# A change to a kernel

A Trainium2 kernel in raw Bass. Each change is traced through the code before it is run; then its result is given, and at the end why.

## The inputs

From the reference program:

~~~python
D_MODEL = 1024
BATCH = 1
SEQ = 128
DEPTH = 2
DEC_BATCH = 1
DEC_SEQ = 128
PAST_LEN = 128
GRID_W = 64
N_EVEN = (DEPTH + 1) // 2
N_ODD = DEPTH // 2
A_W = D_MODEL // 2
DH_A = 64
H_A = A_W // DH_A
NA_KH = 8
NA_KW = 16
QCB = 16
KCB = 32
NCB = GRID_W // QCB
B_W = D_MODEL // 2
DK = 128
DV = 128
H_B = B_W // DK
CONV_K = 3
CHUNK = 64
MIX_W = A_W + B_W
IN_COLS = 3 * A_W + 4 * B_W + 4 * H_B
POOL_WINDOWS = (2, 4, 8, 16)
POOL_G = D_MODEL // len(POOL_WINDOWS)
D_FF = 7 * D_MODEL // 2
N_EXP = 8
TOP_K = 2
EPS = 1e-6
NEG_INF = -1e30
kernel_name = 'hybrid_diffusion_prefix_step'
_drawn_inputs = setup_inputs
def setup_inputs(seed: int = 0) -> dict:
    key = jax.random.key(seed)
    keys = iter(jax.random.split(key, 40))
    def nrm(shape, scale):
        return jax.random.normal(next(keys), shape, jnp.float32) * scale
    d = D_MODEL
    dt = jnp.exp(jax.random.uniform(next(keys), (N_EVEN, 2, H_B), jnp.float32, math.log(1e-3), math.log(1e-1)))
    a_log = jnp.log(jax.random.uniform(next(keys), (N_EVEN, 2, H_B), jnp.float32, 1.0, 16.0))
    return {
        'x_prompt': nrm((BATCH, SEQ, d), 1.0),
        'x_sample': nrm((DEC_BATCH, DEC_SEQ, d), 1.0),
        'cache_k_ctx': nrm((DEC_BATCH, N_EVEN, PAST_LEN, H_A, DH_A), 1.0),
        'cache_v_ctx': nrm((DEC_BATCH, N_EVEN, PAST_LEN, H_A, DH_A), 1.0),
        'state_delta': nrm((DEC_BATCH, N_EVEN, 2, H_B, DK, DV), 0.1),
        'c': nrm((DEC_BATCH, d), 1.0),
        'c_ctx': nrm((d,), 1.0),
        'w_mod': nrm((DEPTH, d, 6 * d), 0.5 * d ** -0.5),
        'b_mod': nrm((DEPTH, 6 * d), 0.02),
        'norm_g': 1.0 + nrm((DEPTH, 2, d), 0.1),
        'final_g': 1.0 + nrm((d,), 0.1),
        'w_in': nrm((N_EVEN, d, IN_COLS), d ** -0.5),
        'conv_w': nrm((N_EVEN, CONV_K, 3 * B_W), CONV_K ** -0.5),
        'a_log': a_log,
        'dt_bias': dt + jnp.log(-jnp.expm1(-dt)),
        'rpb': nrm((N_EVEN, H_A, 2 * NA_KH - 1, 2 * NA_KW - 1), 0.1),
        'o_gain': 1.0 + nrm((N_EVEN, DV), 0.1),
        'w_out': nrm((N_EVEN, MIX_W, d), MIX_W ** -0.5),
        'ffn_gate': nrm((N_EVEN, d, D_FF), d ** -0.5),
        'ffn_up': nrm((N_EVEN, d, D_FF), d ** -0.5),
        'ffn_down': nrm((N_EVEN, D_FF, d), D_FF ** -0.5),
        'pool_w': nrm((N_ODD, len(POOL_WINDOWS), POOL_G, POOL_G), POOL_G ** -0.5),
        'pool_scale': 1.0 + nrm((N_ODD, d), 0.1),
        'w_router': nrm((N_ODD, d, N_EXP), d ** -0.5),
        'moe_gate': nrm((N_ODD, N_EXP, d, D_FF), d ** -0.5),
        'moe_up': nrm((N_ODD, N_EXP, d, D_FF), d ** -0.5),
        'moe_down': nrm((N_ODD, N_EXP, D_FF, d), D_FF ** -0.5),
    }
def setup_inputs(seed=0):
    import zlib
    import numpy as np
    out = dict(_drawn_inputs(seed))
    spreads = {}
    factors = {'rpb': 32.299, 'o_gain': 3.639, 'cache_k_ctx': 3.035}
    for name, (base, spread) in spreads.items():
        noise = np.random.default_rng([zlib.crc32(name.encode()), seed]).standard_normal(out[name].shape)
        drawn = base * np.exp(spread * noise) if base else spread * noise
        out[name] = __import__('jax').numpy.asarray(drawn.astype(out[name].dtype))
    for name, factor in factors.items():
        out[name] = (out[name] * factor).astype(out[name].dtype)
    return out
~~~

## The kernel

This version passes the check below. Parts that the changes do not touch are left out, as marked.

~~~python
from contextlib import ExitStack
import concourse.bass as bass
from concourse import mybir
F32 = mybir.dt.float32
R32 = mybir.dt.float32r
I32 = mybir.dt.int32
U32 = mybir.dt.uint32
BF16 = mybir.dt.bfloat16
ALU = mybir.AluOpType
ACT = mybir.ActivationFunctionType
AX = mybir.AxisListType
P = 128
D = 1024
KT = D // P
NB = 2
H_A, DH_A, A_W = 8, 64, 512
H_B, DK, B_W = 4, 128, 512
GRID_W = 64
# ... lines 19 to 22 left out
NC = D_FF // 512
N_EXP = 8
# ... lines 25 to 29 left out
SPLIT = 3
# ... lines 31 to 38 left out
MOE = FFN + UNITS_E
TOK = 32
POS_G = (3, 2, 4, 2, 3, 3, 3, 2)
POS_RANK = (0, 7, 1, 6, 2, 3, 4, 5)
RANK_CAP = tuple(TOK * POS_G[POS_RANK.index(r)] for r in range(N_EXP))
G_SUM = tuple(sum(POS_G[:i]) for i in range(N_EXP + 1))
REGION = 3 * P
# ... lines 46 to 51 left out
PASS_CHUNKS = 2 * G_SUM[N_EXP]
# ... lines 53 to 58 left out
def part_at(i, phase, g):
    return 4 * G_SUM[i] + PHASES.index(phase) * POS_G[i] + g
def chunk_at(i, c, g):
    return 2 * G_SUM[i] + c * POS_G[i] + g
UNIT_OF = {unit_at(i, ph, u): (i, ph, u) for i in range(N_EXP) for ph in (*PHASES, "D0", "D1")
           for u in range(3 if ph == "D1" else 4)}
PARTS = [(i, ph, g) for i in range(N_EXP) for ph in PHASES for g in range(POS_G[i])]
COUNTED = []
# ... lines 67 to 69 left out
PASS_COUNTED = COUNTED[-1]
STORES = tuple(4 if g == 2 else 8 for g in POS_G)
STORE_SUM = tuple(sum(STORES[:i]) for i in range(N_EXP + 1))
# ... lines 73 to 75 left out
def splits(a, b):
    return [("split", i) for i in range(a, b)]
ORDER = (mods(0) + splits(0, WOUT) + mods(1) + mods(2) + splits(WOUT, WOUT + 2) + mods(3) + mods(4) + splits(WOUT + 2, MOE)
         + mods(5))
AT = {unit: n for n, unit in enumerate(ORDER)}
FFN_N = AT["split", FFN]
MOE_N = len(ORDER)
assert MOE_N % RAW == 0 and UNITS_E % RAW == 0 and FFN % SPLIT == 0 and MOE % SPLIT == 0
# ... lines 84 to 102 stand in the diff
    shape = list(ap.shape)
    shape.insert(axis, n)
    return ap.unsqueeze(axis).broadcast_to(shape)
def build(nc, x_prompt, x_sample, cache_k, cache_v, state0, c, c_ctx, w_mod, b_mod, norm_g, final_g,
          w_in, conv_w, a_log, dt_bias, rpb, o_gain, w_out, ffn_gate, ffn_up, ffn_down, pool_w,
          pool_scale, w_router, moe_gate, moe_up, moe_down,
          y_prompt, y_sample, new_k, new_v, new_state):
    top = ExitStack()
    with top:
# ... lines 112 to 114 left out
        rows_io = nc.dram_tensor("rows_io", (N_EXP * REGION, D), F32, kind="Internal").ap()
        gate_rows = nc.dram_tensor("gate_rows", (4, NB, D), F32, kind="Internal").ap()
        raw_full = [top.enter_context(nc.semaphore(f"raw_full{i}")) for i in range(RAW)]
        ps = top.enter_context(nc.psum_tensor("ps", [P, 8, 512], F32))
# ... lines 119 to 136 left out
        ones = sbuf(top, "ones", [P])
# ... lines 138 to 156 left out
        R = sbuf(mixer, "R", [16, P])
# ... lines 158 to 191 left out
        gate_bc = sbuf(tail, "gate_bc", [2, NB, D])
        tmp = sbuf(tail, "tmp", [NB, 512])
# ... lines 194 to 206 left out
        band = sbuf(tail, "band", [4, P])
# ... lines 208 to 212 left out
        yrow = sbuf(tail, "yrow", [D])
        xrow = sbuf(tail, "xrow", [D])
        finalg = sbuf(tail, "finalg", [D])
        hm = sbuf(tail, "hm", [4, 512])
        iota = sbuf(tail, "iota", [P])
        sup = sbuf(tail, "sup", [P])
        w_rt = sbuf(tail, "w_rt", [KT, 32])
        rt = sbuf(tail, "rt", [16, NB, N_EXP])
# ... lines 221 to 231 left out
        ffT0 = sbuf(tail, "ffT0", [4, 512])
        tail.close()
        ring = (*(flat2(ring_a[:, 2 * k:2 * k + 2].rearrange("p a j n -> p a (j n)")) for k in range(3)),
                ring_b[:, 0],
                *(flat2(raw[:, 2 * k:2 * k + 2].rearrange("p a j n -> p a (j n)")) for k in range(3)),
                ring_b[:, 1])
        ring_full = (s["ring0"], s["ring1"], s["ring2"], s["ring3"], raw_full[0], raw_full[2], raw_full[4], s["ring7"])
        ring_base = (0, 0, 0, 0, *[16 * (MOE_N // RAW)] * 3, 0)
        sgm = gate_bc[:, 0].rearrange("p b (h n) -> p (b h) n", n=512)
        ffT = (ffT0, xn1.rearrange("p b (h n) -> p (b h) n", n=512))
        counted_base = SPLIT + MOE
        hbase = NB * NC
# ... lines 244 to 250 stand in the diff
        mrow0 = M1[:, 0:4].rearrange("p a n -> p (a n)")
        mrow1 = CTa[:, 12:16].rearrange("p a n -> p (a n)")
        mrows = (mrow0, mrow1, mrow1, mrow0, mrow0, sg[:, 0])
        block = top.enter_context(nc.Block())
        def flat(t):
            return t.rearrange("p a b -> p (a b)")
        def load(sp, s0, slot, src):
            sp.wait_ge(s["lo_ready"], s0 - RAW + 1)
            sp.dma_start(raw[:, slot % RAW], src).then_inc(raw_full[slot % RAW], 16)
        def load_unit(sp, unit, src):
            n = AT[unit]
            if n >= RAW:
                kind, i = ORDER[n - RAW]
                sp.wait_ge(s["lo_ready" if kind == "split" else "mod_used"], i + 1)
# ... lines 265 to 268 left out
        def split_hi(act, i, slot, w, turn):
            act.wait_ge(raw_full[slot % RAW], 16 * turn)
            act.wait_ge(s["weights_used"], i + 1)
            nc.scalar.activation(w_hi[:, w % SPLIT], raw[:, slot % RAW], ACT.Copy).then_inc(s["hi_ready"], 1)
        def split_lo(dve, i, slot, w):
            dve.wait_ge(s["hi_ready"], i + 1)
            nc.vector.tensor_tensor(w_lo[:, w % SPLIT], raw[:, slot % RAW], w_hi[:, w % SPLIT].bitcast(F32),
                                    ALU.subtract).then_inc(s["lo_ready"], 1)
        def unit_hi(act, i):
            n = AT["split", i]
# ... lines 279 to 285 left out
        def multiply(pe, i, k, xh, xl, kt0, banks, start, stop, ready=None, done=False):
            pe.wait_ge(s["lo_ready"], i + 1)
            for b, bank in banks:
                cut = slice(b * P, b * P + P)
# ... lines 290 to 309 left out
            last.then_inc(s["weights_used"], 1)
        @block.sync
        def _(sp):
            for part, src in ((rowsA[0:8, :], c_ctx.rearrange("(k p) -> k p", p=P)),
# ... lines 314 to 318 left out
                sp.dma_start(part, src).then_inc(s["rows_loaded"], 16)
# ... lines 320 to 441 left out
            passes = nc.sync.value_load(npass[0:1, 0:1], min_val=1, max_val=3)
# ... lines 443 to 453 left out
        def _(pool):
            steps = [0]
            def step(ins):
                steps[0] += 1
                ins.then_inc(s["pool_step"], 1)
                pool.wait_ge(s["pool_step"], steps[0])
# ... lines 460 to 473 left out
            for r in range(NROW):
                cut = slice(r * GRID_W, (r + 1) * GRID_W)
# ... lines 476 to 497 left out
            nc.gpsimd.tensor_copy(attn[:, :, :], rep(sm[:, 8], 2, P)).then_inc(s["grep_ready"], 1)
# ... lines 499 to 522 left out
            for d in range(2):
                cut = LT.rearrange("p (b d h) n -> p b d h n", b=NB, d=2)[strips[1 - d], :, d, :, strips[d]]
# ... lines 525 to 530 left out
            pool.wait_ge(s["kdf_ready"], 1)
            pool.wait_ge(s["ktok_saved"], 1)
            for d in range(2):
                nc.gpsimd.tensor_tensor(CTa[:, 4 * d:4 * d + 4], b_ch[:, 8:10].rearrange("p a (c n) -> p (a c) n", n=P),
                                        rep(sm[:, 13, 4 * d:4 * d + 4], 2, P), ALU.mult).then_inc(s["kd_ready"], 1)
            def store_gates(n, first, count):
                pool.wait_ge(s["gate_rows_saved"], n)
                cut = slice(2 * (first % 2), 2 * (first % 2) + 2 * count)
                pool.dma_start(gate_rows[first:first + count].rearrange("i b (t p) -> t (i b) p", p=P), grow[0:KT, cut])\
                    .then_inc(s["gate_rows_stored"], 16)
                pool.wait_ge(s["gate_rows_stored"], 16 * n)
            def fetch_gate(i):
                for b in range(NB):
                    pool.dma_start(gate_bc[:, i % 2, b], gate_rows[i, b].partition_broadcast(P))\
                        .then_inc(s["gate_b" if i % 2 else "gate_a"], 16)
            store_gates(1, 0, 2)
            pool.wait_ge(s["qs_turned"], 1)
            fetch_gate(0)
            fetch_gate(1)
            pool.wait_ge(s["y_turned"], 2)
            pool.wait_ge(s["kv_stored"], 32)
            pool.wait_ge(s["state_stored"], 16)
# ... lines 553 to 564 left out
            nc.gpsimd.tensor_tensor(band[:, :, :], band[:, :, :], rep(ident[:, :], 1, 4), ALU.subtract).then_inc(s["band_ready"], 1)
# ... lines 566 to 572 left out
            step(nc.gpsimd.iota(keybase[:, :], pattern=[[-1, N_EXP]], base=N_EXP - 1, channel_multiplier=0,
                                allow_small_or_imprecise_dtypes=True))
            step(nc.gpsimd.memset(keybase[:, 0:1], 64.0 * P))
            for r in range(N_EXP):
                last = nc.gpsimd.memset(caps[:, r:r + 1], float(RANK_CAP[r]))
            step(last)
            nc.gpsimd.iota(iota[:, :], pattern=[[1, P]], base=0, channel_multiplier=0,
                           allow_small_or_imprecise_dtypes=True).then_inc(s["band_ready"], 1)
            pool.wait_ge(s["poolw_loaded"], 32)
            pool.wait_ge(s["scp_ready"], 2)
            for b, w in ((1, poolw1), (0, poolw0)):
                nc.gpsimd.tensor_tensor(w[:, :, :], poolw0[:, :, :], rep(scp[:, 2, :, b], 2, POOL_G), ALU.mult)\
                    .then_inc(s["poolw_scaled"], 1)
            store_gates(2, 2, 1)
            pool.wait_ge(s["x_updated"], 2)
            fetch_gate(2)
            pool.wait_ge(s["route_ready"], 1)
            pool.wait_ge(s["rows_cleared"], 16)
            for b in range(NB):
                pool.wait_ge(s["tokens_saved"], b + 1)
                for i in range(2):
                    nc.gpsimd.indirect_dma_start(rows_io[:, :], bass.IndirectOffsetOnAxis(ap=slot[:, i, b:b + 1], axis=0),
                                                 htok[:, b], None).then_inc(s["rows_sent"], 16)
            store_gates(3, 3, 1)
            pool.wait_ge(s["x_updated"], 4)
            fetch_gate(3)
            def fetch_rows(dst, i, b, name):
                nc.gpsimd.indirect_dma_start(dst, None, rows_io[:, :],
                                             bass.IndirectOffsetOnAxis(ap=kept[:, i, b:b + 1], axis=0)).then_inc(s[name], 16)
            pool.wait_ge(s["route_ready"], 2)
            passes = nc.gpsimd.value_load(npass[0:1, 0:1], min_val=1, max_val=3)
            pool.wait_ge(s["route_ready"], 3)
            pool.wait_ge(s["rows_kept"], passes)
            step(nc.gpsimd.tensor_tensor(flat2(rt[:, 12])[:, 8:14], flat2(rt[:, 12])[:, 8:14], ones[:, 0:6], ALU.mult))
# ... lines 607 to 615 stand in the diff
            def step(ins):
                steps[0] += 1
                ins.then_inc(s["act_step"], 1)
                act.wait_ge(s["act_step"], steps[0])
            def fetch(dst, src, name):
                act.dma_start(dst, src).then_inc(s[name], 16)
            act.wait_ge(s["rows_turned"], 1)
            nc.scalar.activation(csil[:, :], ps[:, 7, 0:16], ACT.Silu).then_inc(s["csil_ready"], 1)
            def copy_rows(g, bank):
                act.wait_ge(s["mod_used"], MOD_KT * (g + 1))
                nc.scalar.activation(mrows[g], ps[:, bank, :], ACT.Copy).then_inc(s["mod_rows_copied"], 1)
            def norm(i):
                xn = xn0 if i == 0 else xn1
                for b in range(NB):
                    if i == 0:
                        act.wait_ge(s["x_loaded"], 32)
                    else:
                        act.wait_ge(s["x_updated"], 2 * i - 1 + b)
                    step(nc.scalar.activation(xn[:, b], x[:, b], ACT.Square, accum_out=sumsq[:, b:b + 1]))
                    nc.scalar.activation(std[:, b:b + 1], sumsq[:, b:b + 1], ACT.Sqrt, scale=1.0 / D, bias=eps[:, 0:1])\
                        .then_inc(s["std_ready"], 1)
            def preload(func, i):
                nc.scalar.activation(junk[:, i:i + 1], eps[:, :], func)
            def modulate(m, i, hTf, hTh=None):
                for b in range(NB):
                    act.wait_ge(s["xn_turned"], 2 * m + b + 1)
# ... lines 642 to 645 left out
                    last.then_inc(s["hT_by_scalar"], 1)
                    if hTh is None:
                        continue
                    act.wait_ge(s["hT_by_scalar"], 2 * m + b + 1)
                    act.wait_ge(s["hT_by_vector"], 2 * m + b + 1)
                    nc.scalar.activation(hTh[:, :, b * P:b * P + P], hTf[:, :, b * P:b * P + P], ACT.Copy)\
                        .then_inc(s["h_hi_ready"], 1)
            norm(0)
            copy_rows(0, 0)
            act.wait_ge(s["scp_ready"], 1)
            modulate(0, 0, hTf0, hTh0)
            def copy_proj(i):
                kind, _ = WIN_ORDER[i]
                act.wait_ge(s["weights_used"], used(2 * i + 1))
# ... lines 660 to 668 left out
                nc.scalar.activation(out, src, ACT.Copy, scale=scale).then_inc(s["proj_saved"], 1)
# ... lines 670 to 675 left out
            act.wait_ge(s["soft_in"], 1)
            act.wait_ge(s["small_loaded"], 64)
# ... lines 678 to 680 left out
            nc.scalar.activation(sm[:, 4], sm[:, 3], ACT.Ln, bias=1.0).then_inc(s["softplus_l"], 1)
# ... lines 682 to 791 left out
            def save_gates(n, bank, first, count):
# ... lines 793 to 795 left out
                cut = slice(2 * (first % 2), 2 * (first % 2) + 2 * count)
# ... lines 797 to 813 left out
            act.wait_ge(s["state_stored"], 16)
# ... lines 815 to 817 left out
            act.dma_start(rows_io.rearrange("(p k) (h n) -> p (k h) n", p=P, n=512), rep(zeros, 1, 2 * REGION * N_EXP // P))\
                .then_inc(s["rows_cleared"], 16)
            def ffn_silu(i_gate):
                act.wait_ge(s["weights_used"], used(i_gate))
                for b in range(NB):
                    nc.scalar.activation(sg[:, b], ps[:, 2 * b, :], ACT.Silu).then_inc(s["silu_ready"], 1)
            def ffn_hidden(c):
                for b in range(NB):
                    act.wait_ge(s["h_turned"], NB * c + b + 1)
                    nc.scalar.activation(hcTh[:, :, b * P:b * P + P], ps[:, 2 * b + 1, :].rearrange("p (t n) -> p t n", n=P),
                                         ACT.Copy).then_inc(s["hc_hi"], 1)
# ... lines 829 to 845 left out
            for b in range(NB):
                act.wait_ge(s["pooled"], 2 * b + 2)
                nc.scalar.activation(hTf1[:, 4:8, b * P:b * P + P], ps[:, 1 - b].rearrange("p (t n) -> p t n", n=P), ACT.Copy)\
                    .then_inc(s["yp_by_scalar"], 1)
# ... lines 850 to 852 left out
            preload(ACT.Exp, 1)
            def save_tokens(b):
                act.wait_ge(s["htok_turned"], b + 1)
                nc.scalar.activation(htok[:, b], ps[:, 4 + 2 * b:6 + 2 * b, :], ACT.Copy).then_inc(s["tokens_saved"], 1)
            save_tokens(0)
            save_tokens(1)
            act.wait_ge(s["mask_ready"], 2)
            nc.scalar.activation(rt[:, 5, :, 1:2], rt[:, 5, :, 0:1], ACT.Exp).then_inc(s["route_exp"], 1)
            preload(ACT.Silu, 2)
            def save_rows(p, i):
                act.wait_ge(s["xg_turned"], N_EXP * p + i + 1)
                q, n = i % 2, TOK * POS_G[i]
                nc.scalar.activation(hTf1[:, :, q * P:q * P + n].rearrange("p (a c) n -> p a c n", c=4),
                                     ps[:, 6:8, :].rearrange("p a (c n) -> p a c n", n=P)[:, :, :, 0:n], ACT.Copy)\
                    .then_inc(s["xg_hi"], 1)
            def save_hidden(p, i, c):
                w = WIDTH[c]
                for g in range(POS_G[i]):
                    at = chunk_at(i, c, g)
                    act.wait_ge(s["h_turned"], hbase + PASS_CHUNKS * p + at + 1)
                    nc.scalar.activation(ffT[c][:, g, 0:w], ps[:, 6 + at % 2, 0:w], ACT.Copy).then_inc(s["hc_hi"], 1)
            def gate_silu(p, i, c):
                w = WIDTH[c]
                act.wait_ge(s["h_ready"], hbase + PASS_CHUNKS * p + chunk_at(i, c, 0))
                for g in range(POS_G[i]):
                    part = part_at(i, f"G{c}", g)
                    act.wait_ge(s["part_done"], PASS_PARTS * p + part + 1)
# ... lines 880 to 887 stand in the diff
                act.wait_ge(s["y_saved"], N_EXP * p + i + 2)
                rows_e = rows_io.rearrange("(e r) n -> e r n", r=REGION)
                for g in range(POS_G[i]):
                    row = TOK * POS_G[i] * p + TOK * g
                    if g == 2 and POS_G[i] == 3:
                        for j in range(4):
                            act.dma_start(rows_e[e, bass.ds(row, TOK), 256 * j:256 * j + 256],
                                          yrow[TOK * j:TOK * j + TOK, 512:768]).then_inc(s["rows_stored"], 16)
                        continue
                    for h in range(2):
                        j = 2 * (g % 2) + h
                        act.dma_start(rows_e[e, bass.ds(row, TOK), 512 * h:512 * h + 512],
                                      yrow[TOK * j:TOK * j + TOK, 512 * (g // 2):512 * (g // 2) + 512])\
# ... lines 901 to 906 stand in the diff
            experts = [0]
            for r in POS_RANK[1:]:
                experts.append(nc.scalar.value_load(order[0:1, r:r + 1], min_val=0, max_val=N_EXP - 1))
            passes = nc.scalar.value_load(npass[0:1, 0:1], min_val=1, max_val=3)
            with act.Fori(0, passes) as p:
                for i in range(N_EXP):
                    if i:
                        save_hidden(p, i - 1, 1)
                    gate_silu(p, i, 0)
                    if i:
                        store_result(p, i - 1, experts[i - 1])
                    save_hidden(p, i, 0)
# ... lines 919 to 934 stand in the diff
            VT = nc.vector.tensor_tensor
            def step(ins):
                steps[0] += 1
                ins.then_inc(s["dve_step"], 1)
                dve.wait_ge(s["dve_step"], steps[0])
            dve.wait_ge(s["rows_turned"], 2)
            dve.wait_ge(s["csil_ready"], 1)
# ... lines 942 to 946 left out
            def save_cols(g, bank):
                dve.wait_ge(s["mod_cols_turned"], g + 1)
                first = (0, 16, 32, 56, 72, None)[g]
                cuts = (((slice(48, 56), slice(0, 2)), (slice(88, 96), slice(2, 4))) if g == 5 else
                        ((slice(first, first + 16), slice(0, 4)),))
                for cut, j in cuts:
                    last = VT(mcol_all[:, cut, :].rearrange("p (j t) b -> p j t b", t=4),
                              ps[:, bank, :].rearrange("p (t j w) -> p j t w", j=4, w=32)[:, j, :, 0:NB],
                              rep(flat(bcol)[:, cut].rearrange("p (j t) -> p j t", t=4), 3, NB), ALU.add)
                last.then_inc(s["mod_cols_saved"], 1)
            def scales(i, saved):
                dve.wait_ge(s["mod_cols_saved"], saved)
                c = 24 * (i % 2) + 8
                step(nc.vector.scalar_tensor_tensor(scp[:, i], mcol[:, i // 2, c:c + 8], 1.0,
                                                    rep(ng_cols[:, i], 2, NB), ALU.add, ALU.mult))
            def inverse_length(i, b):
                dve.wait_ge(s["std_ready"], 2 * i + b + 1)
                step(nc.vector.reciprocal(rstd[:, b:b + 1], std[:, b:b + 1]))
            def norm(i):
                xn = xn0 if i == 0 else xn1
                for b in range(NB):
                    inverse_length(i, b)
                    nc.vector.tensor_scalar(xn[:, b], x[:, b], rstd[:, b:b + 1], None, ALU.mult).then_inc(s["xn_ready"], 1)
            def modulate(m, i, hTf, hTh=None, hTl=None):
                for b in range(NB):
                    dve.wait_ge(s["xn_turned"], 2 * m + b + 1)
# ... lines 973 to 976 left out
                    last.then_inc(s["hT_by_vector"], 1)
                for b in range(NB if hTh is not None else 0):
                    dve.wait_ge(s["h_hi_ready"], 2 * m + b + 1)
                    VT(hTl[:, :, b * P:b * P + P], hTf[:, :, b * P:b * P + P], hTh[:, :, b * P:b * P + P].bitcast(F32),
                       ALU.subtract).then_inc(s["h_lo_ready"], 1)
# ... lines 982 to 984 left out
            dve.sem_inc(s["scp_ready"], 1)
# ... lines 986 to 992 left out
            dve.wait_ge(s["small_loaded"], 64)
            step(VT(col(0).rearrange("p (b n) -> p b n", b=NB), ab[:, :, 0:8], rep(dtb[:, :], 1, NB), ALU.add))
            nc.vector.tensor_scalar(col(2), col(0), 0.0, None, ALU.max)
            nc.vector.scalar_tensor_tensor(col(1), col(0), -1.0, col(0), ALU.mult, ALU.max).then_inc(s["soft_in"], 1)
            dve.wait_ge(s["softplus_l"], 1)
            dve.wait_ge(s["soft_in"], 1)
            nc.vector.tensor_scalar(col(9), col(6), 0.5, 0.5, ALU.mult, ALU.add).then_inc(s["g_ready"], 1)
            step(VT(col(7), col(2), col(4), ALU.add))
            nc.vector.scalar_tensor_tensor(col(8).rearrange("p (b n) -> p b n", b=NB), col(7).rearrange("p (b n) -> p b n", b=NB),
                                           -1.0, rep(sm[:, 5, 0:8], 1, NB), ALU.mult, ALU.mult).then_inc(s["g_ready"], 1)
# ... lines 1003 to 1019 left out
            for b in range(NB):
                dve.wait_ge(s["gcrow_turned"], b + 1)
                for d in range(2):
                    cut = slice(8 * b + 4 * d, 8 * b + 4 * d + 4)
# ... lines 1024 to 1055 left out
            for b in range(NB):
                cut = slice(8 * b, 8 * b + 8)
# ... lines 1058 to 1063 left out
            nc.vector.scalar_tensor_tensor(qv, qv, DK ** -0.5, inv[:, 0:8], ALU.mult, ALU.mult).then_inc(s["qn_ready"], 1)
# ... lines 1065 to 1074 left out
            for b in range(NB):
                dve.wait_ge(s["qk_turned"], b + 1)
                for d in range(2):
                    cut = slice(8 * b + 4 * d, 8 * b + 4 * d + 4)
# ... lines 1079 to 1090 left out
            def update_level(l):
                dve.wait_ge(s["xx_saved"], 4 * l + 4)
                for g in range(4):
                    cut = slice(4 * g, 4 * g + 4)
# ... lines 1095 to 1100 left out
                        nc.vector.tensor_scalar(LT[part, cut, strips[1 - g % 2]], out[part], -1.0, None, ALU.mult).then_inc(s["xx_saved"], 1)
# ... lines 1102 to 1107 left out
            for b in range(NB):
                for d in range(2):
                    cut = slice(8 * b + 4 * d, 8 * b + 4 * d + 4)
# ... lines 1111 to 1139 left out
            nc.vector.tensor_scalar(sm[:, 15, 0:8], sm[:, 14, 0:8], 1.0 / DK, EPS, ALU.mult, ALU.add).then_inc(s["yss_ready"], 1)
# ... lines 1141 to 1155 left out
            def update_half(i, b, h):
                cut = slice(512 * h, 512 * h + 512)
# ... lines 1158 to 1192 left out
            dve.sem_inc(s["scp_ready"], 1)
# ... lines 1194 to 1209 left out
            for b in range(NB):
                inverse_length(2, b)
                nc.vector.tensor_scalar(bandr[:, b], band[:, :, :], rstd[:, b:b + 1], None, ALU.mult).then_inc(s["bandr_ready"], 1)
            for b in range(NB):
                dve.wait_ge(s["pooled"], 2 * b + 1)
                nc.vector.tensor_copy(hTf1[:, 0:4, b * P:b * P + P], ps[:, 2 * b].rearrange("p (t n) -> p t n", n=P))\
                    .then_inc(s["yp_by_vector"], 1)
            dve.wait_ge(s["gate_a"], 64)
            for b in range(NB):
                dve.wait_ge(s["pool_mixed"], b + 1)
                step(update_half(2, b, 0))
                update_half(2, b, 1).then_inc(s["x_updated"], 1)
                dve.wait_ge(s["x_updated"], 4 + b + 1)
# ... lines 1223 to 1225 left out
            dve.wait_ge(s["logits_turned"], 1)
            nc.vector.tensor_copy(lg, ps[:, 0, 0:256]).then_inc(s["logits_saved"], 1)
            dve.wait_ge(s["logits_turned"], 2)
# ... lines 1229 to 1240 left out
            dve.sem_inc(s["mask_ready"], 1)
            VT(rt[:, 5, :, 0:1], rt[:, 1, :, 1:2], rt[:, 1, :, 0:1], ALU.subtract).then_inc(s["mask_ready"], 1)
            dve.wait_ge(s["pos_turned"], 1)
            step(VT(rt[:, 11], ps[:, 1, 0:16].rearrange("p (b e) -> p b e", b=NB), rep(rowbase[:, :], 1, NB), ALU.add))
            def select():
                for b in range(NB):
                    nc.vector.tensor_scalar(sel[:, b], iota[:, :], rt[:, 11, b, 0:1], rt[:, 7, b, 0:1], ALU.is_equal, ALU.mult)\
                        .then_inc(s["sel_ready"], 1)
            select()
            for i in range(2):
                last = VT(rt[:, 8 + i], rt[:, 3 + i], rt[:, 11], ALU.mult)
            step(last)
            step(nc.vector.tensor_reduce(rt[:, 13, 0, 0:4], rt[:, 8:10].rearrange("p i b e -> p (i b) e"), AX.X, ALU.add))
            nc.vector.tensor_copy(slot.rearrange("p i b -> p (i b)"), rt[:, 13, 0, 0:4]).then_inc(s["route_ready"], 1)
            count, key, rank, ranked, by_rank, over = (rk[:, i] for i in range(6))
            step(nc.vector.tensor_copy(count, ps[:, 1, 16:24]))
            step(nc.vector.scalar_tensor_tensor(key, count, float(N_EXP), keybase[:, :], ALU.mult, ALU.add))
            step(VT(pick[:, 0], rep(key, 1, N_EXP), rep(key, 2, N_EXP), ALU.is_gt))
            step(nc.vector.tensor_reduce(rank, pick[:, 0], AX.X, ALU.add))
            step(VT(hot[:, :, :], rep(rank, 1, N_EXP), rep(iota[:, 0:N_EXP], 2, N_EXP), ALU.is_equal))
            VT(pick[:, 0], hot[:, :, :], rep(iota[:, 0:N_EXP], 1, N_EXP), ALU.mult)
            step(VT(pick[:, 1], hot[:, :, :], rep(count, 1, N_EXP), ALU.mult))
            nc.vector.tensor_reduce(ranked, pick[:, 0], AX.X, ALU.add)
            step(nc.vector.tensor_reduce(by_rank, pick[:, 1], AX.X, ALU.add))
            nc.vector.tensor_copy(order[:, :], ranked)
            step(VT(over, by_rank, caps[:, :], ALU.is_gt))
            step(nc.vector.tensor_reduce(rt[:, 12, 0, 0:1], over, AX.X, ALU.max))
            nc.vector.tensor_scalar(npass[:, :], rt[:, 12, 0, 0:1], 2.0, 1.0, ALU.mult, ALU.add).then_inc(s["route_ready"], 1)
            dve.wait_ge(s["route_exp"], 1)
            step(nc.vector.tensor_scalar(rt[:, 5, :, 2:3], rt[:, 5, :, 1:2], 1.0, None, ALU.add))
            step(nc.vector.reciprocal(rt[:, 5, :, 3:4], rt[:, 5, :, 2:3]))
            step(VT(rt[:, 5, :, 4:5], rt[:, 5, :, 3:4], rt[:, 5, :, 1:2], ALU.mult))
# ... lines 1273 to 1278 stand in the diff
            gate_kept = rt[:, 14, 1, 0:4].rearrange("p (i b) -> p i b", i=2)
            gate_late, apart = rt[:, 15, 0, 0:2], rt[:, 15, 0, 2:4]
            moved = rt[:, 15, 1, 0:4].rearrange("p (i b) -> p i b", i=2)
            VT(apart, at[:, 1], at[:, 0], ALU.subtract)
            step(VT(gate_final, final, rt[:, 5, :, 3:5].rearrange("p b i -> p i b"), ALU.mult))
            VT(gate_kept, rt[:, 5, :, 3:5].rearrange("p b i -> p i b"), gate_final, ALU.subtract)
            VT(gate_late, gate_final[:, 0], gate_final[:, 1], ALU.add)
            step(VT(moved, final, rep(apart, 1, 2), ALU.mult))
            VT(at_kept[:, 0], at[:, 0], moved[:, 0], ALU.add)
# ... lines 1288 to 1293 stand in the diff
                for g in range(POS_G[i]):
                    part, at = part_at(i, f"U{c}", g), chunk_at(i, c, g)
                    dve.wait_ge(s["part_done"], PASS_PARTS * p + part + 1)
                    dve.wait_ge(s["silu_ready"], hbase + PASS_CHUNKS * p + at + 1)
                    VT(hm[:, g, 0:w], sgm[:, g, 0:w], ps[:, part % 4, 0:w], ALU.mult).then_inc(s["h_ready"], 1)
            dve.wait_ge(s["route_ready"], 2)
            passes = nc.vector.value_load(npass[0:1, 0:1], min_val=1, max_val=3)
            dve.wait_ge(s["rows_cleared"], 16)
            with dve.Fori(0, passes) as p:
# ... lines 1303 to 1305 left out
                dve.wait_ge(s["xg_turned"], N_EXP * p + 1)
                nc.vector.tensor_scalar(rt[:, 11, :, 0:1], rt[:, 11, :, 0:1], float(TOK * POS_G[0]), None, ALU.subtract)\
                    .then_inc(s["sel_ready"], 1)
                dve.wait_ge(s["sel_ready"], (NB + 1) * p + NB + 1)
                select()
            dve.wait_ge(s["gate_b"], 64)
            dve.wait_ge(s["picked"], 64)
            for b in range(NB):
                acc = picked[b][:, 0]
                step(nc.vector.tensor_scalar(acc, acc, rt[:, 14, 1, b:b + 1], None, ALU.mult))
# ... lines 1316 to 1326 stand in the diff
                nc.vector.scalar_tensor_tensor(xn1[:, b], x[:, b], rstd[:, b:b + 1], finalg[:, :], ALU.mult, ALU.mult)\
                    .then_inc(s["y_ready"], 1)
        @block.tensor
        def _(pe):
            MM = nc.tensor.matmul
            def turn(out, src, n=P):
                return nc.tensor.transpose(out, src, ident[0:n, 0:n])
            pe.sem_inc(s["weights_used"], SPLIT)
            pe.wait_ge(s["consts_ready"], 1)
            pe.wait_ge(s["rows_loaded"], 96)
            turn(ps[:, 7, 0:92], rowsA[0:92, :], 92).then_inc(s["rows_turned"], 1)
            turn(ps[:, 6, 128:224], rowsB[0:96, :], 96).then_inc(s["rows_turned"], 1)
            def mod_product(i, bank):
# ... lines 1340 to 1342 left out
                for j in range(4):
                    last = MM(ps[32 * j:32 * j + 32, bank, :], cstat[:, kt, :], raw[:, n % RAW, j, :],
                              start=kt == 0, stop=kt == MOD_KT - 1)
                last.then_inc(s["mod_used"], 1)
            def turn_cols(g, bank):
                pe.wait_ge(s["mod_rows_copied"], g + 1)
                for t in range(4):
                    last = turn(ps[:, bank, t * P:t * P + P], mrows[g][:, t * P:t * P + P])
                last.then_inc(s["mod_cols_turned"], 1)
            def turn_xn(m, nidx, xn):
                for b in range(NB):
                    pe.wait_ge(s["xn_ready"], 2 * nidx + b + 1)
                    for t in range(KT):
                        last = turn(ps[:, 4 + 2 * b + t // 4, (t % 4) * P:(t % 4 + 1) * P], xn[:, b, t * P:t * P + P])
                    last.then_inc(s["xn_turned"], 1)
# ... lines 1358 to 1364 left out
            pe.wait_ge(s["small_loaded"], 64)
            pe.wait_ge(s["cols_saved"], 1)
            for b in range(NB):
                pe.wait_ge(s["hT_by_scalar"], b + 1)
                pe.wait_ge(s["hT_by_vector"], b + 1)
# ... lines 1370 to 1372 left out
            pe.wait_ge(s["h_lo_ready"], 2)
            pe.wait_ge(s["mod_cols_saved"], 1)
            for i, (kind, _) in enumerate(WIN_ORDER):
                b0 = 4 * (i % 2)
                if i >= 2:
                    pe.wait_ge(s["proj_saved"], i - 1)
                for h in range(2):
# ... lines 1380 to 1383 left out
                    pe.wait_ge(s["lo_ready"], n + 1)
# ... lines 1385 to 1393 left out
                    last.then_inc(s["weights_used"], 1)
            pe.wait_ge(s["proj_saved"], 7)
# ... lines 1396 to 1461 left out
            for b in range(NB):
                for h in range(H_A):
                    at = 4 * (h % 2) + h // 2
                    cut = slice(h * DH_A, h * DH_A + DH_A)
# ... lines 1466 to 1713 left out
            def gather(p):
                pe.wait_ge(s["sel_ready"], (NB + 1) * p + NB)
                pe.wait_ge(s["hc_hi"], hbase + PASS_CHUNKS * p)
                for t in range(KT):
                    for b in range(NB):
                        last = MM(ps[:, 6 + t // 4, (t % 4) * P:(t % 4 + 1) * P], htok[:, b, t * P:t * P + P], sel[:, b],
                                  start=b == 0, stop=b == NB - 1)
                last.then_inc(s["xg_turned"], 1)
# ... lines 1722 to 1730 left out
            def product(p, i, phase, between=None):
                w, q = WIDTH[int(phase[1])], i % 2
                for kt in range(KT):
# ... lines 1734 to 1737 left out
                    for g in range(POS_G[i]):
# ... lines 1739 to 1745 left out
                        if kt == KT - 1:
                            last.then_inc(s["part_done"], 1)
                    if kt % 2 == 1 and kt < KT - 1:
                        last.then_inc(s["weights_used"], 1)
                    if between is not None:
                        between(kt)
            def turn_hidden(p, i, c, g):
                at = chunk_at(i, c, g)
                pe.wait_ge(s["h_ready"], hbase + PASS_CHUNKS * p + at + 1)
                pe.wait_ge(s["hc_hi"], hbase + PASS_CHUNKS * p + at - 1)
                for t in range(WIDTH[c] // P):
                    last = turn(ps[:, 6 + at % 2, t * P:t * P + P], hm[:, g, t * P:t * P + P])
                last.then_inc(s["h_turned"], 1)
# ... lines 1759 to 1763 left out
            def down_product(p, i, c):
                groups, per = POS_G[i], WIDTH[c] // P
                pe.wait_ge(s["hc_hi"], hbase + PASS_CHUNKS * p + chunk_at(i, c, groups - 1) + 1)
                if c == 0:
                    pe.wait_ge(s["y_saved"], N_EXP * p + i + 1)
                for l in range(4 * per):
# ... lines 1770 to 1775 left out
                    for g in range(groups):
                        cut = slice(t * P + TOK * j, t * P + TOK * j + TOK)
# ... lines 1778 to 1782 left out
                        for h in range(2):
                            k = 2 * (g % 2) + h
                            last = MM(ps[TOK * k:TOK * k + TOK, 4 + g // 2, :], ffT[c][:, g, cut],
                                      wt[:, 512 * h:512 * h + 512], start=st, stop=en)
                    if l % 4 == 3:
                        last.then_inc(s["weights_used"], 1)
# ... lines 1789 to 1793 left out
            pe.wait_ge(s["mod_cols_saved"], 6)
            turn_gates(3, 3, 0)
            pe.wait_ge(s["tokens_saved"], 2)
            gather(0)
            pe.wait_ge(s["route_ready"], 2)
            passes = nc.tensor.value_load(npass[0:1, 0:1], min_val=1, max_val=3)
            with pe.Fori(0, passes) as p:
                pe.wait_ge(s["xg_hi"], N_EXP * p + 1)
                for i in range(N_EXP):
                    product(p, i, "G0", turns(p, i - 1, 1) if i else None)
                    if i:
                        down_product(p, i - 1, 1)
                    product(p, i, "U0")
                    product(p, i, "G1", turns(p, i, 0))
                    down_product(p, i, 0)
                    product(p, i, "U1", rows_between(p, i + 1))
                    if i < N_EXP - 1:
# ... lines 1811 to 1818 stand in the diff
_OUTS = [(1, 128, 1024), (1, 128, 1024), (1, 1, 128, 8, 64), (1, 1, 128, 8, 64), (1, 1, 2, 4, 128, 128)]
def kernel(**inputs):
    import numpy as _np
    import concourse.bacc as _bacc
    from concourse import mybir as _mybir
    from concourse.bass_utils import run_bass_kernel_spmd as _run
    nc = _bacc.Bacc("TRN2", target_bir_lowering=False, num_devices=1, dynamic_dma_scratch_size=1024)
# ... lines 1826 to 1835 left out
~~~

## The check

Each version is built for the chip and then run in the instruction-level simulator with its race detector on. The run must end, and the outputs must be finite and agree with the reference within bounds. A version can fail by a data race, a semaphore race, a deadlock, NaN or inf, wrong values, a read of memory that it has not written, or a refusal by the build. The simulator fills memory that was never written with NaN and refuses most reads of bytes that still belong to an earlier tile.

## Change 1, to the kernel above

~~~diff
--- before.py
+++ after.py
@@ -84,19 +84,19 @@
 WIN_ORDER = (("b", 3), ("b", 4), ("b", 5), ("aq", 0), ("ak", 1), ("av", 2), ("z", 6))
 SEMS = """ab_turned act_step attn_masked attn_turned attnT_saved band_ready bandr_ready bias_loaded block_done
 cache_loaded cols_saved consts_ready conv_done conv_mid conv_sum csil_ready ct_ready decay_ready diff_ready
-dve_step egc_ready finalg_loaded g_ready gate_a gate_b gate_rows_saved gate_rows_stored gate_rows_turned
-gc_saved gc_turned gcrow_turned grep_ready h_hi_ready h_lo_ready h_ready h_turned hc_hi hc_lo hi_ready
-hT_by_scalar hT_by_vector htok_turned k_saved k_turned kd_ready kdf_ready kn_ready ks_turned ktok_saved
-ktok_turned kv_stored L_beta L_masked L_turned late0 late1 len_diag len_inverse len_turned lo_ready
-logits_saved logits_turned LT_saved m1_saved m1_turned mask_ready mod_cols_saved mod_cols_turned
-mod_rows_copied mod_used mx_ready o_b_turned o_turned oa_ready p_exp p_in p_turned part_done pgate_ready
-picked pool_mixed pool_step pooled poolw_loaded poolw_scaled pos_turned proj_saved pT_saved qk_turned
-qn_ready qs_turned rhs_ready ring0 ring1 ring2 ring3 ring7 route_exp route_ready rows_cleared rows_done
-rows_kept rows_loaded rows_sent rows_stored rows_turned rq_ready scores_turned scp_ready sel_ready
-silu_ready silu_z small_loaded soft_in softplus_l sq_ready ss_turned state_stored state_turned std_ready
-tokens_saved v_turned vnew_saved vnew_turned weights_used x_loaded x_updated xg_hi xg_turned xn_ready
-xn_turned xrow_loaded xt_saved xt_turned xx_saved xx_turned y_ready y_saved y_stored y_turned yb_ready
-yp_by_scalar yp_by_vector yss_ready ystd_ready yT_hi yT_lo""".split()
+dve_step egc_ready finalg_loaded g_ready gate_a gate_b gate_halves gate_rows_saved gate_rows_stored
+gate_rows_turned gc_saved gc_turned gcrow_turned grep_ready h_hi_ready h_lo_ready h_ready h_turned hc_hi
+hc_lo hi_ready hT_by_scalar hT_by_vector htok_turned k_saved k_turned kd_ready kdf_ready kn_ready ks_turned
+ktok_saved ktok_turned kv_stored L_beta L_masked L_turned late_saved late_sel late_turned len_diag
+len_inverse len_turned lo_ready logits_saved logits_turned LT_saved m1_saved m1_turned mask_ready
+mod_cols_saved mod_cols_turned mod_rows_copied mod_used mx_ready o_b_turned o_turned oa_ready p_exp p_in
+p_turned part_done pgate_ready picked pool_mixed pool_step pooled poolw_loaded poolw_scaled pos_turned
+proj_saved pT_saved qk_turned qn_ready qs_turned rhs_ready ring0 ring1 ring2 ring3 ring7 route_exp
+route_ready rows_cleared rows_kept rows_loaded rows_sent rows_stored rows_turned rq_ready scores_turned
+scp_ready sel_ready silu_ready silu_z small_loaded soft_in softplus_l sq_ready ss_turned state_stored
+state_turned std_ready tokens_saved v_turned vnew_saved vnew_turned weights_used x_loaded x_updated xg_hi
+xg_turned xn_ready xn_turned xrow_loaded xt_saved xt_turned xx_saved xx_turned y_gated y_placed y_ready
+y_saved y_stored y_turned yb_ready yp_by_scalar yp_by_vector yss_ready ystd_ready yT_hi yT_lo""".split()
 def flat2(t):
     return t.rearrange("p a b -> p (a b)")
 def rep(ap, axis, n):
@@ -244,7 +244,8 @@
         at_kept = rt[:, 12, 1, 0:6].rearrange("p (i b) -> p i b", i=3)
         spare = ring[0].rearrange("p (v n) -> p v n", n=D)
         picked = (spare[:, 0:2], spare[:, 2:4])
-        late = (flat2(tmp), xrow[:, :])
+        late_row, late_col = band, tmp[:, 0].rearrange("p (v n) -> p v n", n=P)
+        gate_half = (ring[1][:, 0:512], ring[1][:, 512:1024])
         bandr = hc.rearrange("p b (g n) -> p b g n", n=P)
         lg = tmp[:, 0, 0:256]
         zeros = hm[:, 0]
@@ -607,9 +608,17 @@
             for b in range(NB):
                 for i in range(2):
                     fetch_rows(picked[b][:, i], i, b, "picked")
-            pool.wait_ge(s["rows_done"], 1)
-            for b in range(NB):
-                fetch_rows(late[b], 2, b, f"late{b}")
+            pool.wait_ge(s["gate_b"], 64)
+            pool.wait_ge(s["h_ready"], passes * PASS_CHUNKS + hbase)
+            for b in range(NB):
+                for j in range(4):
+                    cut = slice(TOK * j, TOK * j + TOK)
+                    last = nc.gpsimd.tensor_copy(gate_half[b][cut], gate_bc[cut, 1, b, 512 * (j % 2):512 * (j % 2) + 512])
+                    if j < 3:
+                        step(last)
+                    else:
+                        last.then_inc(s["gate_halves"], 1)
+                        pool.wait_ge(s["gate_halves"], b + 1)
         @block.scalar
         def _(act):
             steps = [0]
@@ -880,8 +889,7 @@
                     nc.scalar.activation(sgm[:, g, 0:w], ps[:, part % 4, 0:w], ACT.Silu).then_inc(s["silu_ready"], 1)
             def store_result(p, i, e):
                 act.wait_ge(s["weights_used"], counted_base + PASS_COUNTED * p + COUNTED[unit_at(i, "D1", 2)])
-                if i:
-                    act.wait_ge(s["rows_stored"], 16 * (STORE_SUM[N_EXP] * p + STORE_SUM[i]))
+                act.wait_ge(s["rows_stored"], 16 * (STORE_SUM[N_EXP] * p + STORE_SUM[i] + 1))
                 w = {2: 512, 3: 768, 4: 1024}[POS_G[i]]
                 nc.scalar.activation(yrow[:, 0:w], ps[:, 4:6, :].rearrange("p a n -> p (a n)")[:, 0:w], ACT.Copy)\
                     .then_inc(s["y_saved"], 1)
@@ -901,6 +909,7 @@
                             .then_inc(s["rows_stored"], 16)
             fetch(finalg[:, :], final_g.partition_broadcast(P), "finalg_loaded")
             act.sem_inc(s["y_saved"], 1)
+            act.sem_inc(s["rows_stored"], 16)
             save_gates(3, 3, 3, 1)
             save_rows(0, 0)
             act.wait_ge(s["route_ready"], 2)
@@ -919,16 +928,17 @@
                     gate_silu(p, i, 1)
                     if i < N_EXP - 1:
                         save_rows(p, i + 1)
-                act.wait_ge(s["rows_stored"], 16 * (STORE_SUM[N_EXP] * p + STORE_SUM[N_EXP - 1]))
+                act.wait_ge(s["rows_stored"], 16 * (STORE_SUM[N_EXP] * p + STORE_SUM[N_EXP - 1] + 1))
                 act.wait_ge(s["weights_used"], counted_base + PASS_COUNTED * p + COUNTED[unit_at(N_EXP - 1, "D0", 3)])
                 act.sem_inc(s["rows_kept"], 1)
                 save_hidden(p, N_EXP - 1, 1)
+                act.wait_ge(s["late_turned"], p + 1)
+                nc.scalar.activation(late_col, ps[:, 0, :].rearrange("p (v n) -> p v n", n=P), ACT.Copy).then_inc(s["late_saved"], 1)
+                save_rows(p + 1, 0)
                 store_result(p, N_EXP - 1, experts[N_EXP - 1])
-                act.wait_ge(s["rows_stored"], 16 * (STORE_SUM[N_EXP] * p + STORE_SUM[N_EXP]))
-                save_rows(p + 1, 0)
-            act.sem_inc(s["rows_done"], 1)
             preload(ACT.Sqrt, 3)
             norm(4)
+            act.wait_ge(s["rows_stored"], passes * (16 * STORE_SUM[N_EXP]) + 16)
         @block.vector
         def _(dve):
             steps = [0]
@@ -1273,6 +1283,12 @@
             step(VT(rt[:, 8:10].rearrange("p i b e -> p (i b) e"), rt[:, 3:5].rearrange("p i b e -> p (i b) e"),
                     rep(hot[:, POS_RANK[N_EXP - 1]], 1, 4), ALU.mult))
             step(nc.vector.tensor_reduce(rt[:, 13, 1, 0:4], rt[:, 8:10].rearrange("p i b e -> p (i b) e"), AX.X, ALU.add))
+            last_start = rt[:, 12, 0, 1:2]
+            step(nc.vector.tensor_scalar(last_start, ranked[:, POS_RANK[N_EXP - 1]:POS_RANK[N_EXP - 1] + 1], float(REGION), None, ALU.mult))
+            step(nc.vector.scalar_tensor_tensor(last_start, rt[:, 12, 0, 0:1], 2.0 * TOK * POS_G[N_EXP - 1], last_start,
+                                                ALU.mult, ALU.add))
+            step(nc.vector.scalar_tensor_tensor(rt[:, 13, 1, 0:4], rt[:, 13, 0, 0:4], last_start, rt[:, 13, 1, 0:4],
+                                                ALU.is_ge, ALU.mult))
             final = rt[:, 13, 1, 0:4].rearrange("p (i b) -> p i b", i=2)
             at = rt[:, 13, 0, 0:4].rearrange("p (i b) -> p i b", i=2)
             gate_final = rt[:, 14, 0, 0:4].rearrange("p (i b) -> p i b", i=2)
@@ -1288,6 +1304,15 @@
             VT(at_kept[:, 1], at[:, 1], moved[:, 1], ALU.subtract)
             step(VT(at_kept[:, 2], at[:, 1], moved[:, 0], ALU.subtract))
             nc.vector.tensor_copy(kept[:, :, :], at_kept).then_inc(s["route_ready"], 1)
+            place = rt[:, 14, 0, 4:8].rearrange("p (h b) -> p h b", h=2)
+            step(nc.vector.tensor_scalar(place[:, 0], at_kept[:, 2], last_start, None, ALU.subtract))
+            step(nc.vector.tensor_scalar(place[:, 1], place[:, 0], float(TOK), float(TOK), ALU.is_ge, ALU.mult))
+            step(VT(place[:, 0], place[:, 0], place[:, 1], ALU.add))
+            step(nc.vector.tensor_scalar(place[:, 1], place[:, 0], float(TOK), None, ALU.add))
+            for b in range(NB):
+                for h in range(2):
+                    nc.vector.tensor_scalar(late_row[:, 2 * b + h], iota[:, :], place[:, h, b:b + 1], gate_late[:, b:b + 1],
+                                            ALU.is_equal, ALU.mult).then_inc(s["late_sel"], 1)
             def hidden(p, i, c):
                 w = WIDTH[c]
                 dve.wait_ge(s["h_turned"], hbase + PASS_CHUNKS * p + chunk_at(i, c, 0))
@@ -1316,11 +1341,18 @@
                 step(nc.vector.scalar_tensor_tensor(acc, picked[b][:, 1], rt[:, 14, 1, 2 + b:3 + b], acc, ALU.mult, ALU.add))
                 step(VT(acc, acc, gate_bc[:, 1, b], ALU.mult))
                 step(VT(x[:, b], x[:, b], acc, ALU.add))
-            for b in range(NB):
-                dve.wait_ge(s[f"late{b}"], 16)
-                step(VT(late[b], late[b], gate_bc[:, 1, b], ALU.mult))
-                nc.vector.scalar_tensor_tensor(x[:, b], late[b], rt[:, 15, 0, b:b + 1], x[:, b], ALU.mult, ALU.add)\
-                    .then_inc(s["x_updated"], 1)
+            dve.wait_ge(s["weights_used"], passes * PASS_COUNTED + counted_base)
+            for b in range(NB):
+                dve.wait_ge(s["gate_halves"], b + 1)
+                VT(ffT0[:, b], gate_half[b], ps[:, 4, :], ALU.mult).then_inc(s["y_gated"], 1)
+            for b in range(NB):
+                for h in range(2):
+                    half = x[:, b, 512 * h:512 * h + 512]
+                    dve.wait_ge(s["y_placed"], 2 * b + h + 1)
+                    last = VT(half, half, ps[:, (2 * b + h + 1) % 4, :], ALU.add)
+                    if h == 0:
+                        step(last)
+                last.then_inc(s["x_updated"], 1)
             dve.wait_ge(s["finalg_loaded"], 16)
             for b in range(NB):
                 inverse_length(4, b)
@@ -1811,8 +1843,18 @@
                         pe.wait_ge(s["xg_hi"], N_EXP * p + i + 2)
                 for g in range(POS_G[N_EXP - 1]):
                     turn_hidden(p, N_EXP - 1, 1, g)
+                pe.wait_ge(s["late_sel"], 2 * NB)
+                for v in range(2 * NB):
+                    last = turn(ps[:, 0, v * P:v * P + P], late_row[:, v])
+                last.then_inc(s["late_turned"], 1)
+                gather(p + 1)
                 down_product(p, N_EXP - 1, 1)
-                gather(p + 1)
+                pe.wait_ge(s["late_saved"], p + 1)
+            for b in range(NB):
+                pe.wait_ge(s["y_gated"], b + 1)
+                for h in range(2):
+                    MM(ps[:, (2 * b + h + 1) % 4, :], late_col[:, 2 * b + h], ffT0[:, b], start=True, stop=True)\
+                        .then_inc(s["y_placed"], 1)
 _INS = ["x_prompt", "x_sample", "cache_k_ctx", "cache_v_ctx", "state_delta", "c", "c_ctx", "w_mod", "b_mod", "norm_g",
         "final_g", "w_in", "conv_w", "a_log", "dt_bias", "rpb", "o_gain", "w_out", "ffn_gate", "ffn_up", "ffn_down",
         "pool_w", "pool_scale", "w_router", "moe_gate", "moe_up", "moe_down"]
~~~

### Trace

1. Hunks in order.
 - SEMS: adds `gate_halves`, `late_saved`, `late_sel`, `late_turned`, `y_gated`, `y_placed`; drops `late0`, `late1`, `rows_done`.
 - Names: `late_row` is `band`, `late_col` is `tmp[:, 0]`, `gate_half` is `ring[1][:, 0:1024]`.
 - Pool: the late row fetch is replaced by eight 32-partition copies.
 - `store_result`: waits on `rows_stored` with an offset of 16.
 - Scalar prologue: `sem_inc(rows_stored, 16)`.
 - Scalar loop tail: saves bank 0, runs `save_rows(p + 1, 0)` before the last store; final wait after `norm(4)`.
 - Vector routing: `last_start` in `rt[:, 12, 0, 1:2]`, a narrower `final`.
 - Vector: `place` in `rt[:, 14, 0, 4:8]`, four selector tiles.
 - Vector tail: reads bank 4 into `ffT0`, adds banks 1, 2, 3, 0 to `x`.
 - Tensor: transposes selectors into bank 0, gathers before the last down product, four final matmuls.

2. Semaphore names. `late0`, `late1` and `rows_done` lose their increments and waits in the same diff. Every new name stands in SEMS. Closed.

3. Is `last_start` right? `POS_RANK[7]` is 5, and `ranked` at 5 is the expert of rank 5. It is multiplied by REGION, 384. `rt[:, 12, 0, 0:1]` holds the overflow flag, so 2 * 32 * 2 = 128 is added when there are three passes. The last pass of position 7 starts at row 64 * 2 = 128, or at 0 with one pass. The numbers agree. `is_ge` then `mult` restricts `final` to that expert's rows in the last pass. Each instruction carries `step`, so the scalar operand is complete before its use. `rt[:, 12, 0, 1]` lies outside `at_kept`, which is `rt[:, 12, 1, 0:6]`.

4. Is `place` right? For position 7 with two groups, `down_product` puts half h of group g at partitions `TOK * k`, k = 2g + h, all in bank 4. Local row 5 lies at 5 and 37; local row 40 at 72 and 104. `place[:, 0]` is r + 32 * (r >= 32): 5 and 72. `place[:, 1]` adds 32: 37 and 104. `at_kept[:, 2]` equals `at0` when choice 0 is final and `at1` otherwise. A token that is not final has `gate_late` 0, so an accidental match gives a zero column.

5. Pool also writes `at_kept`, multiplying `flat2(rt[:, 12])[:, 8:14]` by `ones`. Can that meet the new read? Pool first waits `rows_kept >= passes`. Scalar reaches that increment only after chunks that need Vector's `h_ready` in the loop, and Vector read `at_kept[:, 2]` before entering it. Ordered.

6. `late_row` over `band`: Vector's printed reads of `band` into `bandr` precede it, and Pool's last printed write precedes `band_ready`. `late_col` over `tmp[:, 0]`: `lg` is used earlier by Vector, and Scalar writes only after `late_sel`, then `late_turned`. Both close.

7. Bank 0 for the selector transposes. Position 7 has parts 80 to 87. With the phases in G0, U0, G1, U1 order, G1 takes 84 and 85 (banks 0, 1) and U1 takes 86 and 87 (banks 2, 3). `turn_hidden` has waited on the last `h_ready`, and `hidden` waits on `silu_ready`, so the bank 0 reader is done. The next product follows `pe.wait_ge(s["late_saved"], p + 1)`. Trips 0, 1 and 2 need 1, 2 and 3, one increment each.

8. Does the moved gather deadlock? Tensor turns the hidden chunks and selectors, then `gather(p + 1)` waits for `sel_ready` at 3(p+1)+2 and `hc_hi` at the pass end. Scalar supplies `hc_hi` in `save_hidden(p, 7, 1)`. Vector waits on `xg_turned` 8p+1, already past, and selects. Scalar then waits for `late_turned` and `xg_turned` 8p+9, both issued before the down product, and only afterwards waits for the down product in `store_result`. No cycle. `save_rows(p + 1, 0)` writes half q = 0 of `hTf1`; position 7 uses q = 1. The gather writes banks 6 and 7 while the down product writes 4 and 5.

9. Counts of `rows_stored`. STORES is 8, 4, 8, 4, 8, 8, 8, 4, total 52. First wait: 16, met by `sem_inc`. Position 0 in pass 1: 16 * 53, all earlier stores. Final wait: passes * 832 + 16. Each wait names the full sum issued so far, so partial completions cannot meet it early. The Trainium skill (DMA: Bandwidth & Descriptors) says a DMA's semaphore should be dedicated and 0 at its first DMA use; here it is 16. The arithmetic is consistent, but the departure remains a small risk.

10. `gate_half` in `ring[1]`. The last expert's U1 weights are used up once `h_ready` reaches `passes * PASS_CHUNKS + hbase`. With 23 units per expert, 184 per pass, the last slot 1 unit is 177. If the stream runs D0, U1, D1, unit 177 is the first of U1, consumed before that wait. The load loop is left out, so later prefetch cannot be read here. `gate_bc[:, 1]` is covered by `gate_b` 64; `sgm` uses only index 0. Copies start at partitions 0, 32, 64, 96 and touch only SBUF, and columns alternate `j % 2`, matching step 4.

11. Final matmuls. `late_col[:, v]` is [position, token], the moving operand [position, 512], so the output is [token, 512]. Banks 1, 2, 3, 0 have no pending readers after steps 7 and 8. `ffT0` is rewritten only after the full `weights_used` count. Each `VT` has one PSUM input. `x_updated` rises once per b, as before, so `norm(4)` still waits correctly. `norm(4)` overwrites `xn1`, the c = 1 operand, only after the matmuls that read it.

12. Bank 4 at the end. Vector runs `VT(ffT0[:, b], gate_half[b], ps[:, 4, :], ...)` after `weights_used`; Scalar's last `store_result` reads `ps[:, 4:6, :]` cut to 512 columns, also bank 4, after the same count. Does a line order the two? None does: `gate_halves` depends on `h_ready`, not on `y_saved`. Both only read, so the bytes cannot differ by order. The Trainium skill (PSUM — Partial Sum Buffer) says that two engines reading one bank and quadrant together also collide on the chip. This is therefore a real hazard. Overlap is likely if weight loads delay the down product. Whether the simulator reports two reads is not shown; as a race over bytes it has no writer.

13. DRAM: the last store overlaps Pool's `picked` fetch, but kept indices exclude rows of the last expert's last pass (step 3), and earlier-pass rows are covered by `rows_stored` before `rows_kept`. Disjoint rows.

14. Weighing: values, counts and the loop order hold. The riskiest new access is the unordered pair of reads of bank 4; no line orders it, and only the lack of a writer makes it harmless to values. Next comes the DMA semaphore that starts at 16. The forecast is a narrow pass, with a bank conflict as the likeliest failure.

Verdict before the run: it passes the check (chance of passing: 60 in 100).

### Result

The version failed with a data race.

~~~text
RaceCondition: Serialization hazard (Pool instruction with Q7 core 2 reading SBUF partitions 32-47 then Pool instruction with Q7 core 0 reading SBUF partitions 32-47): the earlier instruction completes at semaphore $181 >= 64 and engine Pool has only waited for $181 >= 0 when the current instruction issues; two Q7 cores both reading, or both writing, the same 16 SBUF partitions at the same time can corrupt data and hang the Pool engine (seen on trn2 hardware). Make the Pool engine wait for the earlier instruction's completion before it issues the current one.
Earlier instruction:
I-3250 :  PL DMACopy out=[dt.float32@ring_a_set+3072:[[12288, 128], [1, 1024]]] in=[dt.float32@rows_io_set:[[1024, 3072], [1, 1024]], dt.uint32@kept_set+3:[[6, 128], [1, 1]], R[Pool_last_index_3248]] queue=qPoolDynamic mode=Copy oob_is_err=True cce_op=AluOpType.bypass single_packet=False ant_dge_precooked=False  update:S[picked]+=16
Current instruction:
I-3259 :  PL TensorCopy wait:S[pool_step]>=83 out=[dt.float32@ring_a_set+397312:[[12288, 32], [1, 512]]] in=[dt.float32@gate_bc_set+133632:[[4096, 32], [1, 512]]]  update:S[pool_step]++1
~~~

## Trying a fix

The message pairs two Pool instructions. I-3250 is the fourth `fetch_rows(picked[b][:, i], ...)`, b = 1 and i = 1: `kept_set+3`, output at 3 * 1024, complete at `picked` ($181) 64. Its core 2 reads offsets on partitions 32-47. I-3259 is the new copy with b = 0, j = 1: 397312 is 32 * 12288 + 4096, `ring[1]` at partition 32. Cores count from that start, so core 0 reads 32-47. Pool waits on `gate_b` and `h_ready`, never on `picked`; only Vector does. The added copies starting off partition 0 set it off. Pool needs the full 64 before them. The printed `rows_sent` scatters read `slot` likewise without a printed Pool wait, so they get one too. The unordered bank 4 reads of step 12 are mended by Vector waiting for the last `y_saved`.

~~~diff
--- before.py
+++ after.py
@@ -609,4 +609,6 @@
                 for i in range(2):
                     fetch_rows(picked[b][:, i], i, b, "picked")
+            pool.wait_ge(s["rows_sent"], 64)
+            pool.wait_ge(s["picked"], 64)
             pool.wait_ge(s["gate_b"], 64)
             pool.wait_ge(s["h_ready"], passes * PASS_CHUNKS + hbase)
@@ -1343,4 +1345,5 @@
                 step(VT(x[:, b], x[:, b], acc, ALU.add))
             dve.wait_ge(s["weights_used"], passes * PASS_COUNTED + counted_base)
+            dve.wait_ge(s["y_saved"], passes * N_EXP + 1)
             for b in range(NB):
                 dve.wait_ge(s["gate_halves"], b + 1)
~~~

Four fetches and four scatters each give 64, so both Pool waits are reachable and hold the copies until every offset read is done. The copies already wait for one another. `y_saved` ends at 8 * passes + 1, supplied by Scalar without needing Vector's tail, so no cycle arises. What remains is a second fault hidden behind this one, most likely reuse of `ring[1]` by loads in the left-out lines or the reordered gather. Chance of passing: 82 in 100.

The patched version passed the check.

The run confirms that the waits together clear the check; it was not on a chip. The `picked` wait cures the reported fault and gives up the overlap of fetches and copies. The `y_saved` wait orders the two readers of bank 4 and gives up their overlap. Neither that hunk nor the `rows_sent` wait was tested alone, and no report asked for either. Left-out lines of other engines may already order the scatters before the copies, so the printed code does not show that the `rows_sent` wait was needed. `act.sem_inc(s["rows_stored"], 16)` stays in the patched version, with the small risk that step 9 names.

## Why change 1 failed

The deciding rule, from the message: two Q7 cores may not both read, or both write, the same 16 partitions at once. The GPSIMD page of the Trainium skill supports the ordering half: consecutive Pool instructions are no barrier between the cores. Before the change Pool issued only full-height fetches here, so each core kept its own partitions. A chip can be harmed: the hazard is real on trn2, with corrupt data or a hung Pool engine.

The trace in hindsight. The forecast was wrong. Step 10 noted "Copies start at partitions 0, 32, 64, 96 and touch only SBUF" and did not ask which core serves which partitions, nor which earlier Pool instructions had completed. The only printed wait on `picked` was Vector's `dve.wait_ge(s["picked"], 64)`, which holds back nothing on Pool.

Step 12's hazard, two engines reading bank 4 with nothing between them, is sound by the PSUM page. Step 14 is false where it says that the lack of a writer makes the pair harmless to values: by the same page, colliding reads mostly return wrong data on a chip. It did not cause this report, and whether the checker would have refused it was not run. The patched version no longer has it, since Vector waits for `y_saved` at `passes * N_EXP + 1`. The recounts of 52 stores, 832 and 184 units hold. Step 8 misstates one thing without consequence: the last down product does not write banks 4 and 5, because position 7 has two groups and `4 + g // 2` is 4 for both, as step 4 says; the gather's banks 6 and 7 are disjoint either way.

To carry over. When a change adds Pool compute on operands whose start partition differs from that of earlier Pool instructions, map each Q7 core to its partitions from each start. Then check that a wait or an explicit drain on Pool covers the completion of each earlier Pool instruction in which a different core reads, where the new one reads too, or writes, where the new one writes too, the same 16 partitions, offset reads of indirect DMAs included.
